# A change to a kernel

A Trainium2 kernel in raw Bass. Each change is traced through the code before it is run; then its result is given, and at the end why.

## The inputs

From the reference program:

~~~python
D_MODEL = 1024
BATCH = 1
SEQ = 128
DEPTH = 2
DEC_BATCH = 1
DEC_SEQ = 256
PAST_LEN = 128
GRID_W = 64
CHUNK = 128
EPS = 1e-6
A_GROUPS = 8
A_GROUP_DIM = 64
A_WIDTH = A_GROUPS * A_GROUP_DIM
B_HEADS = 8
B_QK_DIM = 64
B_V_DIM = 2 * B_QK_DIM
B_QK_WIDTH = B_HEADS * 2 * B_QK_DIM
B_WIDTH = B_HEADS * B_V_DIM
ROPE_THETA = 10000.0
ROPE_AXIS_DIM = B_QK_DIM // 2
ROPE_FREQS = ROPE_AXIS_DIM // 2
C_GROUPS = 4
C_GROUP_DIM = 128
C_WIDTH = C_GROUPS * C_GROUP_DIM
N_BRANCHES = 3
SPLIT_SIZES = (A_WIDTH, A_WIDTH, B_QK_WIDTH, B_QK_WIDTH, B_WIDTH, C_WIDTH, N_BRANCHES * D_MODEL)
IN_COLS = A_WIDTH * 2 + B_QK_WIDTH * 2 + B_WIDTH + C_WIDTH + N_BRANCHES * D_MODEL
N_EXPERTS = 16
N_EXPERT_GROUPS = 4
EXPERTS_PER_GROUP = N_EXPERTS // N_EXPERT_GROUPS
TOP_K = 2
D_EXPERT = 512
kernel_name = "hybrid_flow_prefix_diffattn_gmlp_fnet_moe"
_drawn_inputs = setup_inputs
def setup_inputs(seed: int = 0) -> dict:
    key = jax.random.key(seed)
    ks = iter(jax.random.split(key, 40))
    f32 = jnp.float32
    def nrm(shape, scale=1.0):
        return jax.random.normal(next(ks), shape, f32) * scale
    D = D_MODEL
    return {
        'x_prompt': nrm((BATCH, SEQ, D)),
        'x_sample': nrm((DEC_BATCH, DEC_SEQ, D)),
        'cache_k': nrm((DEC_BATCH, DEPTH, PAST_LEN, B_HEADS, 2 * B_QK_DIM)),
        'cache_v': nrm((DEC_BATCH, DEPTH, PAST_LEN, B_HEADS, B_V_DIM)),
        'c': nrm((DEC_BATCH, D)),
        'c_ctx': nrm((D,)),
        'w_mod': nrm((DEPTH, D, 6 * D), 0.1 * D ** -0.5),
        'b_mod': nrm((DEPTH, 6 * D), 0.02),
        'norm1_w': 1.0 + nrm((DEPTH, D), 0.02),
        'norm2_w': 1.0 + nrm((DEPTH, D), 0.02),
        'w_in': nrm((DEPTH, D, IN_COLS), D ** -0.5),
        'a_norm_w': 1.0 + nrm((DEPTH, A_WIDTH), 0.02),
        'a_w_s': nrm((DEPTH, A_GROUPS, CHUNK, CHUNK), CHUNK ** -0.5),
        'a_b_s': 1.0 + nrm((DEPTH, A_GROUPS, CHUNK), 0.1),
        'q_norm_w': 1.0 + nrm((DEPTH, B_QK_DIM), 0.02),
        'k_norm_w': 1.0 + nrm((DEPTH, B_QK_DIM), 0.02),
        'lambda_qk': nrm((DEPTH, 4, B_QK_DIM), 0.1),
        'subln_w': 1.0 + nrm((DEPTH, B_V_DIM), 0.02),
        'w_br_a': nrm((DEPTH, A_WIDTH, D), A_WIDTH ** -0.5),
        'w_br_b': nrm((DEPTH, B_WIDTH, D), B_WIDTH ** -0.5),
        'w_br_c': nrm((DEPTH, C_WIDTH, D), C_WIDTH ** -0.5),
        'w_out': nrm((DEPTH, D, D), D ** -0.5),
        'router_w': nrm((D, N_EXPERTS), D ** -0.5),
        'router_b': nrm((N_EXPERTS,), 0.01),
        'w_e_gate': nrm((DEPTH, N_EXPERTS, D, D_EXPERT), D ** -0.5),
        'w_e_up': nrm((DEPTH, N_EXPERTS, D, D_EXPERT), D ** -0.5),
        'w_e_down': nrm((DEPTH, N_EXPERTS, D_EXPERT, D), D_EXPERT ** -0.5),
    }
def setup_inputs(seed=0):
    import zlib
    import numpy as np
    out = dict(_drawn_inputs(seed))
    spreads = {}
    factors = {'cache_k': 3.346,
     'cache_v': 2.938,
     'norm1_w': 2.834,
     'norm2_w': 8.0,
     'a_norm_w': 8.0,
     'a_b_s': 8.0,
     'q_norm_w': 8.0,
     'k_norm_w': 2.8,
     'lambda_qk': 8.0,
     'subln_w': 8.0,
     'router_b': 6.254}
    for name, (base, spread) in spreads.items():
        noise = np.random.default_rng([zlib.crc32(name.encode()), seed]).standard_normal(out[name].shape)
        drawn = base * np.exp(spread * noise) if base else spread * noise
        out[name] = __import__('jax').numpy.asarray(drawn.astype(out[name].dtype))
    for name, factor in factors.items():
        out[name] = (out[name] * factor).astype(out[name].dtype)
    return out
~~~

## The kernel

This version passes the check below. Parts that the changes do not touch are left out, as marked.

~~~python
import math
import concourse.bass as bass
from concourse import mybir
F32 = mybir.dt.float32
F32R = mybir.dt.float32r
I32 = mybir.dt.int32
ACT = mybir.ActivationFunctionType
ALU = mybir.AluOpType
AX = mybir.AxisListType
P = 128
DEPTH = 2
D = 1024
NT = 3
T = NT * P
KD = D // P
# ... lines 16 to 21 left out
NE = 16
# ... lines 23 to 48 left out
for _name, _g, _s in BRANCHES[:2]:
    for _h in range(2):
        USES.append(("gate", _g, _h, 4))
        USES.append(("br", _name, _h, _s // 2))
USES += [("gate", BRANCHES[2][1], h, 4) for h in range(2)]
# ... lines 54 to 59 left out
def lay_stream():
# ... lines 61 to 68 left out
    for l in range(DEPTH):
        for i, n in enumerate(FIRST_ORDER if l == 0 else ()):
# ... lines 71 to 89 left out
PAIR_CHUNK = [c for c, (kind, _) in enumerate(CHUNKS) if kind == "pair"]
MOD_CHUNK = {which: c - 1 for c, (kind, which) in enumerate(CHUNKS) if kind == "mod"}
# ... lines 92 to 94 left out
MOD_COUNT = {(l, n, half): 2 * i + half + 1 for i, (l, n) in enumerate(BLOCKS) for half in range(2)}
def own_slot(l, n, half):
    if n in MOD_FRONT:
        return 4 + (MOD_AHEAD if l else FIRST_OWN).index((n, half)), l + 1
    if n in MOD_DENSE:
        return half, 5 * l + MOD_DENSE.index(n) + 1
# ... lines 101 to 108 left out
GATE_USES = [u for u, use in enumerate(USES) if use[0] == "gate"]
BR_USES = [u for u, use in enumerate(USES) if use[0] == "br"]
# ... lines 111 to 120 left out
AUX = R_YA + 4
R_YB = AUX
# ... lines 123 to 129 stand in the diff
PARTS_IN = ('gathered0', 'gathered1', 'parts_in2')
NO_TOKEN = 2 * T
COMBINED = 6
PER = dict(
# ... lines 134 to 143 left out
    qkT_acc=HEADS, qT_done=HEADS, kT_done=HEADS, score_acc=2 * HEADS, score_max=3 * HEADS,
    exp_done=3 * HEADS, diff_done=3 * HEADS, aT_acc=2 * HEADS, aT_copied=2 * HEADS,
# ... lines 146 to 152 stand in the diff
    comb_acc=COMBINED, comb_done=COMBINED, x_ready=NT,
    small_in=16 * 4, cache_in=16 * 2, kv_out=16 * 2, dft_in=16 * 3,
# ... lines 155 to 164 left out
def build(nc, io):
    sems = {}
    def sem(name):
        if name not in sems:
            sems[name] = nc.alloc_semaphore(name)
        return sems[name]
    def at(name, l, k):
        return l * PER[name] + CREDIT.get(name, 0) + k
    top = [(nc.sbuf_base + 63) // 64 * 64]
    def place(name, shape, dt, offset=None):
        size = 4 * math.prod(shape[1:])
        if offset is None:
            offset = top[0]
            top[0] += (size + 31) // 32 * 32
        return nc.alloc_sbuf_tensor_at(name, shape, dt, offset=offset)
# ... lines 180 to 183 left out
    x = place("x", [P, NT, D], F32)
# ... lines 185 to 197 left out
    gbc = place("gbc", [P, 2, 2, D], F32)
    side = gbc_at + 8 * D
# ... lines 200 to 202 left out
    merged = place("merged", [P, NT, D], F32, r_uv)
    xn = place("xn", [P, NT, D], F32, r_uv)
# ... lines 205 to 213 left out
    vv = place("vv", [P, NT, D], F32, r_vv)
# ... lines 215 to 220 left out
    junk = place("junk", [P, D], F32, r_yc)
    full = place("full", [P, 2, T], F32, r_yc + 4096)
    qsq = place("qsq", [P, D], F32, side + 4096)
# ... lines 224 to 242 left out
    h2 = place("h2", [P, NT, D], F32, r_qk)
    xg = place("xg", [P, 2, ROW], F32, r_qk + 12288)
    y = place("y", [P, NT, D], F32, r_vv)
# ... lines 246 to 248 left out
    oe_rows = [place("oe_row_even", [P, D], F32, r_ya), place("oe_row_odd", [P, D], F32, r_z)]
    y_second = [place("y_second0", [P, D], F32, gbc_at), place("y_second1", [P, D], F32, gbc_at + 4096),
                place("y_second2", [P, D], F32, r_z + 8192)]
    oes = [place("oe_even", [P, 2, D], F32R, r_ya), place("oe_odd", [P, 2, D], F32R, r_z)]
    oe = place("oe_over", [P, 2, D], F32R, r_ya + 8192)
    pickT1 = place("pickT_over", [P, NT, P], F32R, r_ya + 16384)
    eaT_last = place("eaT_last", [P, 2, 4, P], F32R, r_uv)
    sg = place("sg", [P, W], F32, r_kc)
    ae = place("ae", [P, W], F32, r_kc + 2048)
    rt = place("rt", [P, 8, 192], F32, r_z)
    ident = place("ident", [P, P], F32)
    tri = place("tri", [P, 2, P], F32, r_kc + 7168)
    iota = place("iota", [P, T], F32, r_f + 4096)
# ... lines 262 to 272 stand in the diff
    sel2 = place("sel2", [P, 2], F32)
    selb = place("selb", [P, 2, P], F32)
    rope0 = place("rope0", [P, 2, 2, P], F32, r_yc + 9216)
# ... lines 276 to 300 left out
    gate = place("gate", [P, NT, 2 * NE], F32)
    cnt = place("cnt", [P, 8], F32)
    flag = place("flag", [P, 2], I32)
    assert top[0] <= nc.sbuf_usable_end, (top[0], nc.sbuf_usable_end)
# ... lines 305 to 311 stand in the diff
    w_out = io["w_out"].rearrange("l k n -> (l k) n")
    w_br = {b: io["w_br_" + b].rearrange("l k n -> (l k) n") for b in "abc"}
    w_eg = io["w_e_gate"].rearrange("l e k n -> (l e k) n")
# ... lines 315 to 319 left out
        def link(self, ins):
            self.n += 1
            ins.then_inc(self.sem, 1)
            self.eng.wait_ge(self.sem, self.n)
# ... lines 324 to 342 left out
    def is_expert(e, n):
        return isinstance(e, int) and e == n
# ... lines 345 to 364 left out
    def sync_program(sp):
# ... lines 366 to 368 left out
        def load(c, src, row, col):
# ... lines 370 to 372 left out
            sp.dma_start(raw[:, c % RAW, :, :],
                         src[bass.ds(row, 2 * P), col:col + W].rearrange("(k p) n -> p k n", p=P)
                         ).then_inc(landed[c % RAW], 16)
        def load_mod(l, n, half):
            for i in range(2):
                load(MOD_CHUNK[l, n, half] + i, w_mod, l * D + half * W + 2 * P * i, n * W)
        def small_loads(l):
            rows = [(lamv[:, :, :], io["lambda_qk"][bass.ds(l, 1), :, :].broadcast_to([P, 4, DQ])),
                    (rope0[:, :, :, :], io["t_rope"]),
                    (anorm[:, :], io["a_norm_w"][bass.ds(l, 1), :].broadcast_to([P, W])),
                    (ws[:, :, :], io["a_w_s"][bass.ds(l, 1), :, :, :].rearrange("a g p q -> p (a g) q"))]
            for i, name in enumerate(("q_norm_w", "k_norm_w")):
                for m in range(MAPS):
                    sp.dma_start(qkn[:, i, m, :], io[name][bass.ds(l, 1), :].broadcast_to([P, DQ])
# ... lines 387 to 391 left out
        for i, n in enumerate(FIRST_ORDER):
# ... lines 393 to 399 left out
            for half in range(2):
                if in_own_buffer(0, n, half):
                    slot, _ = own_slot(0, n, half)
                    sp.dma_start(own[slot][:, :, :],
                                 w_mod[bass.ds(half * W, 4 * P), n * W:(n + 1) * W].rearrange("(k p) n -> p k n", p=P)
# ... lines 405 to 407 left out
        for l in range(DEPTH):
            p = DENSE0[l]
            for kind, which, half, pairs in USES:
                for k in range(pairs):
# ... lines 412 to 415 left out
                    if kind == "in":
                        load(c, w_in, l * D + 2 * P * k, which * W)
                    elif kind == "gate":
                        load(c, w_in, l * D + 2 * P * k, IN_COLS - 3 * D + which * D + half * W)
                    elif kind == "br":
                        load(c, w_br[which], l * pairs * 2 * P + 2 * P * k, half * W)
                    else:
                        load(c, w_out, l * D + 2 * P * k, half * W)
                    p += 1
                    i, odd = divmod(p - DENSE0[l] - CLEAR_AT, 2)
                    if 0 <= i < 6 and odd == 0:
                        sp.dma_start(part_rows[i * P:(i + 1) * P, :], io["t_zeros"].broadcast_to([P, D])).then_inc(sem("zeroed"), 16)
# ... lines 428 to 438 left out
            def load_up(e, i, q):
                place = expert_chunk(l, 0, q)[0]
                src = (w_eg, w_eu)[i // 4]
                sp.dma_start(raw[:, place, :, :],
                             src[bass.ds((l * NE + e) * D + i % 4 * 2 * P, 2 * P), :].rearrange("(p k) n -> p k n", k=2)
                             ).then_inc(landed[place], 16)
            def load_down(e, i, q):
                place = expert_chunk(l, 0, q)[0]
                if is_expert(e, NE - 1):
                    src = w_ed[bass.ds((l * NE + e) * W + i % 2 * 2 * P, 2 * P), i // 2 * W:(i // 2 + 1) * W].rearrange("(k p) n -> p k n", p=P)
                else:
                    src = w_ed[bass.ds((l * NE + e) * W + i * P, P), :].rearrange("p (k n) -> p k n", k=2)
# ... lines 451 to 458 left out
            def expert(e, k):
                last = is_expert(e, NE - 1)
# ... lines 461 to 467 left out
            def turn(e, b):
                for i in range(6):
                    sp.wait_ge(sem(f"over_dve{l}"), over_at("dve", e, b, OVER_DVE["pick"] if i == 0 else OVER_DVE[f"c{i - 1}"]))
                    src = (w_eg, w_eg, w_eu, w_eu, w_ed, w_ed)[i]
                    row = (l * NE + e) * (D if i < 4 else W) + (i % 2 * W if i < 4 else 0)
                    col = 0 if i < 4 else (i % 2) * W
                    sp.dma_start(raw[:, 0:2, :, :].rearrange("p c k n -> p (c k) n"), src[bass.ds(row, 4 * P), col:col + W].rearrange("(k p) n -> p k n", p=P)
# ... lines 475 to 481 left out
    def tensor_program(pe):
        T3 = ((0, 0), (0, 1), (1, 0))
        def mm3(out, act_hl, w_hl, start, stop):
            for n, (i, j) in enumerate(T3):
# ... lines 486 to 498 left out
        def mod_part(l, n, half, bank):
# ... lines 500 to 511 left out
            if n in GATES and half:
                pe.wait_ge(sem("brow_in"), 32 * (l + 1))
                last = pe.matmul(ps[0:32, bank, :], selb[0:1, 0, 0:32], brow[0:1, GATES.index(n), :], start=False, stop=True)
            last.then_inc(sem("mod_used"), 1)
        def turn_columns(l, n, slot, bank, at0):
            pe.wait_ge(sem("modrow_done"), BLOCKS.index((l, n)) + 1)
# ... lines 518 to 521 left out
        def spread_gate(l, n, slot, bank, g):
            if g == 0:
                pe.wait_ge(sem("modrow_done"), BLOCKS.index((l, n)) + 1)
            pe.matmul(ps[:, bank, :], selb[:, g, :], modrow[:, slot, :], start=True, stop=True
                      ).then_inc(sem("gate_acc"), 1)
        def gates_before(l, n, g):
            return 2 * GATE_BLOCKS.index((l, n)) + g
# ... lines 529 to 531 left out
        def block_part(blocks, n, half):
            i = [m for _, m in blocks].index(n)
            l = blocks[i][0]
            if i >= 2 and half == 0:
                pe.wait_ge(sem("modrow_done"), BLOCKS.index((l, n)) - 1)
            mod_part(l, n, half, i % 2)
        def block_columns(blocks, n):
            i = [m for _, m in blocks].index(n)
            turn_columns(blocks[i][0], n, i % 2, 5, 8 * n)
        def block_gate(blocks, n, g, bank=2):
            i = [m for _, m in blocks].index(n)
# ... lines 543 to 545 left out
        def front_columns(n):
            turn_columns(0, n, FIRST_ORDER.index(n) % 2, 5, 8 * n)
        for half in range(2):
# ... lines 549 to 558 left out
        for l in range(DEPTH):
# ... lines 560 to 587 left out
            def bank_free(prev, t):
                if prev < FIRST_BR:
                    pe.wait_ge(sem("in_evac"), at("in_evac", l, prev + 1))
                elif prev in GATE_USES:
                    pe.wait_ge(sem("gate_evac"), at("gate_evac", l, 3 * GATE_USES.index(prev) + t + 1))
                else:
                    pe.wait_ge(sem("br_evac"), at("br_evac", l, 3 * BR_USES.index(prev) + t + 1))
            def dense():
                p = DENSE0[l]
                for u, (kind, which, half, pairs) in enumerate(USES[:-1]):
# ... lines 598 to 671 left out
            def beside_dense(p):
# ... lines 673 to 698 left out
                elif p == 64:
                    mod_part(l, 5, 0, 7)
                    mod_part(l, 5, 1, 7)
                    pe.wait_ge(sem("gate_evac"), at("gate_evac", l, 3 * GATE_USES.index(AFTER) + 3))
# ... lines 703 to 829 left out
            for h in range(HEADS):
                if h and h % 2 == 0:
                    pump(2 if h == 4 else 1)
                if h < 2:
                    if h == 0:
                        pe.wait_ge(sem("modrow_done"), BLOCKS.index((l, 5)) + 1)
# ... lines 836 to 1090 left out
            for u, (t, half) in enumerate(LAST_UNITS):
                if t == 0:
                    pe.wait_ge(sem("out_ready"), at("out_ready", l, 2 + half))
                if LAST_BANKS[u] in LAST_BANKS[:u]:
                    pe.wait_ge(sem("comb_done"), at("comb_done", l, LAST_BANKS.index(LAST_BANKS[u]) + 1))
# ... lines 1096 to 1100 left out
    def scalar_program(act):
        chain = Chain(act, "act_chain")
        link = chain.link
# ... lines 1104 to 1128 left out
        def gate_row(l, n, bank, g):
            act.wait_ge(sem("gate_acc"), 2 * GATE_BLOCKS.index((l, n)) + g + 1)
            act.activation(gbc[:, n // 10, g, (n % 2) * W:(n % 2 + 1) * W], ps[:, bank, :], ACT.Copy
                           ).then_inc(sem("gate_done"), 1)
        def mod_columns(l, n, bank):
            act.wait_ge(sem("col_acc"), COL_BLOCKS.index((l, n)) + 1)
            o = 8 * (n - MOD_DENSE[0])
            act.activation(mcol[:, o:o + 8], ps[:, bank, 0:8], ACT.Copy).then_inc(sem("mcol_done"), 1)
        def block_row(blocks, n):
            i = [m for _, m in blocks].index(n)
            if i >= 2 and blocks[i - 2][1] not in GATES:
                act.wait_ge(sem("col_acc"), COL_BLOCKS.index(blocks[i - 2]) + 1)
# ... lines 1141 to 1159 left out
        for l in range(DEPTH):
# ... lines 1161 to 1236 left out
            def evac(u):
# ... lines 1238 to 1241 left out
                if kind == "gate":
                    n = GATE_USES.index(u)
# ... lines 1244 to 1283 left out
            if l == 0:
                act.wait_ge(sem("const_in"), 16 * N_CONST)
                act.wait_ge(sem("rw_zero"), 4)
                act.activation(tokens_r[:, :, :], tokens[:, :, :], ACT.Copy)
# ... lines 1288 to 1327 left out
            for dst, name in ((kc, "cache_k"), (vc, "cache_v")):
                act.dma_start(dst[:, :, :], io[name][0, bass.ds(l, 1), :, :, :].rearrange("a s h d -> s (a h) d")
# ... lines 1330 to 1360 left out
            act.dma_start(io["new_v"][0, bass.ds(l, 1), :, :, :].rearrange("a s h d -> s (a h) d"),
                          vv[:, 0, :].rearrange("p (h d) -> p h d", h=HEADS)).then_inc(sem("kv_out"), 16)
            act.wait_ge(sem("qk_normed"), at("qk_normed", l, 1))
            act.dma_start(io["new_k"][0, bass.ds(l, 1), :, :, :].rearrange("a s h d -> s (a h) d"),
# ... lines 1365 to 1420 left out
            for i in range(2):
                n = GATES[2 * i]
                act.dma_start(brow[0:1, 2 * i:2 * i + 2, :],
                              io["b_mod"][bass.ds(l, 1), n * W:(n + 2) * W].rearrange("a (n w) -> a n w", w=W)
# ... lines 1425 to 1482 left out
            def row_copy(i):
                t, half = i // 2, i % 2
                base = 6 if t == 1 else 2
                act.wait_ge(sem("back_acc"), at("back_acc", l, i + 1))
# ... lines 1487 to 1493 stand in the diff
            if more:
                block_row(blocks, 1)
# ... lines 1496 to 1511 left out
                block_row(blocks, 3)
            else:
# ... lines 1514 to 1521 stand in the diff
            else:
                gate_row(l, 11, 1, 1)
            def expert_hi(e, q):
                place, value = expert_chunk(l, e, q)
                act.wait_ge(landed[place], value)
                if isinstance(e, int) and e == 0 and q < RING:
                    act.wait_ge(sem("pair_used"), MOE0[l] - (MOE0[l] - 1 - q) % RING)
                elif not (isinstance(e, int) and e == 0 and q < RING_MOE):
# ... lines 1530 to 1539 left out
            def act_hi(count, dst=eaT):
                act.wait_ge(sem("eT_acc"), at("eT_acc", l, 1) + count)
                act.activation(dst[:, 0, :, :], ps[:, 0, :].rearrange("p (k n) -> p k n", k=4), ACT.Copy
                               ).then_inc(sem("eT_hi"), 1)
            def out_row(e, k):
                act.wait_ge(sem("pair_used"), used_at(l, e, HEAD + 11))
                if not (isinstance(e, int) and e < 2):
                    name = f"scattered{k % 2}"
                    act.wait_ge(sem(name), (e - k % 2) * 8 + at(name, l, 0))
                act.activation(oe_rows[k % 2][:, :].rearrange("p (b n) -> p b n", b=2), ps[:, 4:6, :], ACT.Identity,
                               scale=slot_gate[:, k % 4:k % 4 + 1]).then_inc(sem("out_hi"), 1)
            def out_hi(k, pair):
                act.wait_ge(sem("pair_used"), pair)
                act.wait_ge(sem("scattered0"), at("scattered0", l, 16 * LOOSE // 2))
                act.activation(oes[k % 2][:, 0, :].rearrange("p (b n) -> p b n", b=2), ps[:, 4:6, :], ACT.Identity,
                               scale=slot_gate[:, k % 4:k % 4 + 1]).then_inc(sem("out_hi"), 1)
            def expert(e, k):
                late = isinstance(e, int)
                if is_expert(e, NE - 1):
                    out_hi(k + 3, used_at(l, e, HEAD - 1))
                    return
                if not is_expert(e, 0):
                    out_row(e - 1, k + 3)
                expert_hi(e, 14)
                act_hi(e)
                for q in (15, 16, 17):
                    expert_hi(e, q)
                gate_part(e, used_at(l, e, HEAD + 3))
                expert_hi(e, 18)
                expert_hi(e, 19)
# ... lines 1570 to 1578 stand in the diff
            for half in range(2):
                act.wait_ge(sem("X_acc"), at("X_acc", l, 1 + half))
                act.activation(xeT[:, 0, 0, 4 * half:4 * half + 4, :], ps[:, 3 + half, :].rearrange("p (k n) -> p k n", k=4), ACT.Copy
# ... lines 1582 to 1597 left out
            for half in range(2):
                act.wait_ge(sem("pair_used"), used_at(l, NE - 1, HEAD + 1 + 2 * half))
                act.activation(oes[1][:, 0, half * W:(half + 1) * W], ps[:, 6 + half, :], ACT.Identity,
                               scale=slot_gate[:, k:k + 1]).then_inc(sem("out_hi"), 1)
# ... lines 1602 to 1627 left out
    def gpsimd_program(pool):
        def low_parts(first, end):
            for p in range(first, end):
                if LOW[p][0] == "lo_pool":
# ... lines 1632 to 1640 stand in the diff
        pool.memset(mask[:, NT, :], 0.0).then_inc(sem("rw_zero"), 1)
        for l in range(DEPTH):
            low_parts(DENSE0[l], MOE0[l])
            pool.dma_start(table_slots, no_token[:, :]).then_inc(sem("table"), 16)
            last_row = pool.to_reg(T - 1)
            last_slot = pool.to_reg(P * NE - 1)
            def fetch_rows(e, k):
                if e < PICKED:
                    pool.wait_ge(sem("idx_ready"), at("idx_ready", l, 1) + e)
                    index = slot_index[:, e:e + 1]
                else:
                    pool.wait_ge(sem("xe_ready"), at("xe_ready", l, e))
                    index = slot_table[:, e, 0:1]
# ... lines 1654 to 1663 stand in the diff
                                        oe_rows[k % 2][:, :], None,
                                        bounds_check=last_part, oob_is_err=False).then_inc(sem(name), 16)
            last_part = pool.to_reg(2 * T - 1)
# ... lines 1667 to 1669 left out
            pool.wait_ge(sem("table"), at("table", l, 16))
            pool.wait_ge(sem("slot_done"), at("slot_done", l, 2))
            for t in range(NT):
                for s in range(2):
                    pool.indirect_dma_start(table_rows[:, :],
                                            bass.IndirectOffsetOnAxis(ap=table_row[:, t, s:s + 1], axis=0),
                                            table_data[:, t, s, :], None,
                                            bounds_check=last_slot, oob_is_err=False).then_inc(sem("table"), 16)
            fetch_rows(2, 2)
            pool.wait_ge(sem("table"), at("table", l, 16 * (2 * NT + 1)))
            pool.dma_start(slot_table[:, :, :].rearrange("p e c -> p (e c)"), table_slots).then_inc(sem("table"), 16)
            pool.wait_ge(sem("table"), at("table", l, 16 * (2 * NT + 2)))
# ... lines 1682 to 1687 left out
            for t in range(NT):
                both = part_rows[2 * P * t:2 * P * (t + 1), :].rearrange("(p s) n -> p s n", s=2)
                for s, dst in enumerate((y[:, t, :], y_second[t][:, :])):
# ... lines 1691 to 1694 left out
    def vector_program(dve):
        chain = Chain(dve, "dve_chain")
        link = chain.link
# ... lines 1698 to 1712 left out
        def columns(l, i):
            if i == 0:
                dve.wait_ge(sem("col_acc"), COL_BLOCKS.index((l, 3)) + 1)
# ... lines 1716 to 1726 left out
        for l in range(DEPTH):
            def aux(r):
                return ps[:, 6 + r % 2, :]
            def tile_mean(n):
                t = n % NT
                dve.wait_ge(sem("sumsq"), at("sumsq", l, n + 1))
                if n < NT:
                    dve.tensor_scalar(st[:, 3 + t:4 + t], st[:, t:t + 1], 1.0 / D, EPS, ALU.mult, ALU.add
                                      ).then_inc(sem("meansq"), 1)
                else:
                    dve.tensor_scalar(st[:, 3 + t:4 + t], st[:, t:t + 1], st[:, 12 + t:13 + t], 1.0 / D, ALU.add, ALU.mult
# ... lines 1738 to 1743 left out
            def norm_cols(which, r0):
                def low(j):
                    dve.wait_ge(sem("hT_hi"), at("hT_hi", l, which * KD + j + 1))
                    dve.sem_inc(sem("aux_free"), 1)
                    dve.tensor_tensor(hTl[:, j, :], full[:, j % 2, :], hTh[:, j, :].bitcast(F32), ALU.subtract
# ... lines 1749 to 1766 left out
            def split_lo(out, hi_part, r, name, n, ready):
                dve.wait_ge(sem(name), at(name, l, n + 1))
                dve.tensor_tensor(out, aux(r)[:, 0:T], hi_part.bitcast(F32), ALU.subtract
# ... lines 1770 to 1789 left out
            dve.tensor_reduce(lam[:, 0:2], lamv[:, 0:4:2, :], AX.X, ALU.add).then_inc(sem("lam_dot"), 1)
# ... lines 1791 to 1801 left out
            def sums(s):
                three = slice(s * NT, (s + 1) * NT)
                for t in range(NT):
                    i = s * NT + t
                    dve.wait_ge(sem("qk_sumsq"), at("qk_sumsq", l, i + 1))
                    dve.tensor_reduce(qst[:, i, :], qsq[:, :].rearrange("p (n d) -> p n d", d=DQ), AX.X, ALU.add
# ... lines 1808 to 1866 left out
            link(dve.tensor_tensor(lam[:, 4:5], lam[:, 3:4], lam[:, 2:3], ALU.subtract))
            dve.tensor_tensor(lam[:, 5:6], lam[:, 4:5], laminit[:, l, 0:1], ALU.subtract
# ... lines 1869 to 1920 left out
            def maxima(h):
                for t in (1, 0, 2):
# ... lines 1923 to 1929 left out
                    link(dve.tensor_reduce(mx[:, t, :], src, AX.X, ALU.max))
# ... lines 1931 to 1957 left out
            for t in range(NT):
                dve.wait_ge(sem("o_sq"), at("o_sq", l, t + 1))
                dve.tensor_reduce(qst[:, t, 0:8], o_sq[:, t, :].rearrange("p (h d) -> p h d", h=HEADS), AX.X, ALU.add
# ... lines 1961 to 1971 left out
            for h in range(HEADS):
                r = R_YB + h
                dve.wait_ge(sem("yb_hi"), at("yb_hi", l, h + 1))
                dve.scalar_tensor_tensor(ybT[:, h, 1, :], aux(r)[:, 0:T], subc[:, 0:1], ybT[:, h, 0, :].bitcast(F32),
                                         ALU.mult, ALU.subtract).then_inc(sem("aux_free"), 1)
                dve.wait_ge(sem("aux_free"), at("aux_free", l, r + 1))
                dve.sem_inc(sem("yb_ready"), 1)
            def merged_lo(k):
                r = R_MERGED + k
                dve.wait_ge(sem("mT_hi"), at("mT_hi", l, k + 1))
                dve.scalar_tensor_tensor(mT[:, 1, k, :], aux(r)[:, 0:T], 0.5, mT[:, 0, k, :].bitcast(F32),
                                         ALU.mult, ALU.subtract).then_inc(sem("aux_free"), 1)
# ... lines 1984 to 2006 left out
            link(dve.tensor_scalar(st[:, 12:15], st[:, 12:15], D * EPS, None, ALU.add))
# ... lines 2008 to 2031 left out
            sb, selv, gt, eq = rt[:, 0, 0:48], rt[:, 1, 0:48], rt[:, 2, :], rt[:, 3, :]
            rank, pair, grank, wgt, den = rt[:, 4, 0:48], rt[:, 5, 0:12], rt[:, 5, 16:28], rt[:, 6, 0:48], rt[:, 7, 0:6]
            link(dve.tensor_tensor(sb.rearrange("p (t e) -> p t e", t=NT), s_r[:, :, :],
                                   rb[:, :].unsqueeze(1).to_broadcast([P, NT, NE]), ALU.add))
            def ranks(vals, out, n):
# ... lines 2037 to 2041 left out
                dve.tensor_tensor(gv, vj, vi, ALU.is_gt)
# ... lines 2043 to 2045 left out
                link(dve.tensor_reduce(out.rearrange("p (g i) -> p g i", i=EG), gv, AX.X, ALU.add))
# ... lines 2047 to 2049 left out
            link(dve.tensor_reduce(pair, wgt.rearrange("p (g i) -> p g i", i=EG), AX.X, ALU.add))
# ... lines 2051 to 2059 left out
            link(dve.tensor_reduce(sb.rearrange("p (g i) -> p g i", i=EG), g4, AX.X, ALU.add))
            link(dve.tensor_copy(gate[:, :, NE:2 * NE], sb.rearrange("p (t e) -> p t e", t=NT)))
            link(dve.tensor_tensor(wgt, s_r[:, :, :].rearrange("p t e -> p (t e)"), m48, ALU.mult))
            link(dve.tensor_reduce(den[:, 0:3], wgt.rearrange("p (t e) -> p t e", t=NT), AX.X, ALU.add))
            link(dve.reciprocal(den[:, 3:6], den[:, 0:3]))
            dve.tensor_tensor(gate[:, :, 0:NE], wgt.rearrange("p (t e) -> p t e", t=NT),
                              den[:, 3:6].unsqueeze(2).to_broadcast([P, NT, NE]), ALU.mult).then_inc(sem("gate_ready"), 1)
            dve.wait_ge(sem("gate_ready"), at("gate_ready", l, 1))
# ... lines 2068 to 2071 left out
            link(dve.tensor_reduce(cnt[:, 0:1], ps[:, 4, 48:64], AX.X, ALU.max))
            dve.tensor_scalar(flag[:, 0:1], cnt[:, 0:1], float(P - SLOT_BASE), None, ALU.is_gt).then_inc(sem("flag_ready"), 1)
            dve.sem_inc(sem("slot_done"), 1)
            def expert_lo(e, q):
                if q % PAIRS_EXPERT in POOL_Q:
                    return
                dve.wait_ge(sem("hi_done"), used_at(l, e, q))
                dve.tensor_tensor(wxl[:, q % RING_MOE, :, :], raw[:, expert_chunk(l, 0, q)[0], :, :],
                                  wxh[:, q % RING_MOE, :, :].bitcast(F32), ALU.subtract).then_inc(sem("lo_dve"), 1)
            def make_pick(e, k):
                for t in range(NT):
                    ins = dve.tensor_scalar(pick[:, k % 2, t, :], iota[:, 0:P], slot[:, t, bass.ds(e, 1)], None, ALU.is_equal)
                ins.then_inc(sem("pick_ready"), 1)
            def slot_rows(e, k, out):
                dve.wait_ge(sem("idx_acc"), at("idx_acc", l, 1) + e)
                dve.tensor_scalar(slot_index[:, k % 4:k % 4 + 1], out[:, 0:1], float(NO_TOKEN), None, ALU.add)
                dve.tensor_scalar(slot_token[:, k % 4, :], out, float(NO_TOKEN), None, ALU.add).then_inc(sem("idx_ready"), 1)
            def turned_pick(e, k):
                dve.wait_ge(sem("table"), at("table", l, 16 * (2 * NT + 2)))
                link(dve.tensor_copy(slot_token[:, k, 0:1], slot_table[:, e, 0:1]))
# ... lines 2092 to 2105 stand in the diff
                dve.wait_ge(sem("silu_done"), at("silu_done", l, 1) + count)
                dve.wait_ge(sem("pair_used"), pair)
                dve.tensor_tensor(ae[:, :], ps[:, 3, :], sg[:, :], ALU.mult).then_inc(sem("a_done"), 1)
            def act_lo(count, dst=eaT):
                dve.wait_ge(sem("eT_hi"), at("eT_hi", l, 1) + count)
                dve.tensor_tensor(dst[:, 1, :, :], ps[:, 0, :].rearrange("p (k n) -> p k n", k=4),
                                  dst[:, 0, :, :].bitcast(F32), ALU.subtract).then_inc(sem("eT_ready"), 1)
            def out_lo(count, k):
                dve.wait_ge(sem("out_hi"), at("out_hi", l, 1) + count)
                dve.scalar_tensor_tensor(oes[k % 2][:, 1, :].rearrange("p (b n) -> p b n", b=2), ps[:, 4:6, :],
                                         slot_gate[:, k % 4:k % 4 + 1],
                                         oes[k % 2][:, 0, :].bitcast(F32).rearrange("p (b n) -> p b n", b=2),
                                         ALU.mult, ALU.subtract).then_inc(sem("out_ready"), 1)
            def expert(e, k):
                late = isinstance(e, int)
                more_picks = not (late and e + 3 >= NE)
                if is_expert(e, NE - 1):
                    out_lo(e - 1, k + 3)
# ... lines 2124 to 2129 stand in the diff
                for q in range(17, 20):
                    expert_lo(e, q)
                if not (late and e + 2 >= NE):
                    rows_lo(e + 2, k + 2, at("xe_hi", l, 4) + e)
# ... lines 2134 to 2145 stand in the diff
            make_pick(0, 0)
            make_pick(1, 1)
            slot_rows(0, 0, ps[:, 6, 0:2])
            slot_rows(1, 1, ps[:, 7, 0:2])
# ... lines 2150 to 2160 stand in the diff
            link(dve.tensor_reduce(rt[:, 3, 3:6], second3, AX.X, ALU.add))
            dve.tensor_tensor(table_row[:, :, 0], rt[:, 3, 0:3], rt[:, 3, 3:6], ALU.subtract)
            link(dve.tensor_copy(table_row[:, :, 1], rt[:, 3, 3:6]))
            dve.sem_inc(sem("slot_done"), 1)
            if l + 1 < DEPTH:
                columns(l + 1, 0)
# ... lines 2167 to 2174 stand in the diff
                expert_lo(0, 1 + half)
            expert_lo(0, 3)
            expert_lo(0, 4)
            slot_rows(2, 2, ps[:, 0, 0:2])
            for q in range(5, 9):
                expert_lo(0, q)
            rows_lo(1, 1, at("xe_hi", l, 3))
            gated(0, used_at(l, 0, 7))
            for q in range(9, 14):
                expert_lo(0, q)
# ... lines 2185 to 2190 left out
            def turn(e, b):
# ... lines 2192 to 2196 left out
                def chunk(i):
                    wait_act(OVER_ACT[f"c{i}"])
                    dve.tensor_tensor(wl[:, 0:2, :, :], raw[:, 0:2, :, :],
                                      wh[:, 0:2, :, :].bitcast(F32), ALU.subtract
                                      ).then_inc(over_dve, 1)
                dve.tensor_scalar(cnt[:, 2:5], slot[:, :, bass.ds(e, 1)].rearrange("p t a -> p (t a)"),
                                  float(-P * b), None, ALU.add).then_inc(sem(f"over_col{l}"), 1)
                dve.tensor_copy(cnt[:, 5:8], gate[:, :, bass.ds(e, 1)].rearrange("p t a -> p (t a)")
# ... lines 2205 to 2210 left out
                dve.tensor_tensor(xeT1[:, 1, :, :], ps[:, 0:2, :].rearrange("p b (k n) -> p (b k) n", k=4),
                                  xeT1[:, 0, :, :].bitcast(F32), ALU.subtract).then_inc(over_dve, 1)
# ... lines 2213 to 2218 left out
                dve.tensor_tensor(ae[:, :], ps[:, 3, :], sg[:, :], ALU.mult).then_inc(over_dve, 1)
                wait_act(OVER_ACT["a_hi"])
                dve.tensor_tensor(eaT[:, 1, :, :], ps[:, 5, :].rearrange("p (k n) -> p k n", k=4),
                                  eaT[:, 0, :, :].bitcast(F32), ALU.subtract).then_inc(over_dve, 1)
# ... lines 2223 to 2225 left out
                dve.tensor_tensor(oe[:, 1, :].rearrange("p (b n) -> p b n", b=2), ps[:, 0:2, :],
                                  oe[:, 0, :].bitcast(F32).rearrange("p (b n) -> p b n", b=2), ALU.subtract
# ... lines 2228 to 2238 left out
            def last_lo(half):
                dve.wait_ge(sem("out_hi"), at("out_hi", l, NE + half))
                cols = slice(half * W, (half + 1) * W)
                dve.scalar_tensor_tensor(oes[1][:, 1, cols], ps[:, 6 + half, :], slot_gate[:, k:k + 1],
                                         oes[1][:, 0, cols].bitcast(F32), ALU.mult, ALU.subtract).then_inc(sem("out_ready"), 1)
# ... lines 2244 to 2246 left out
            for u, (t, half) in enumerate(LAST_UNITS):
# ... lines 2248 to 2259 left out
    o_sq = place("o_sq", [P, NT, D], F32, r_z)
# ... lines 2261 to 2288 left out
def tables():
# ... lines 2290 to 2295 left out
    t["t_tokens"] = np.stack([(s * np.arange(T, dtype=f) - NO_TOKEN).reshape(NT, P).T for s in (1, 2)], 2).copy()
    t["t_zeros"] = np.zeros((1, D), f)
# ... lines 2298 to 2323 left out
def kernel(**inputs):
# ... lines 2325 to 2332 left out
    for name, a in arrays.items():
        io[name] = nc.dram_tensor(name, a.shape, F32, kind="ExternalInput").ap()
    for name, shape in _OUTS:
        io[name] = nc.dram_tensor(name, shape, F32, kind="ExternalOutput").ap()
# ... lines 2337 to 2339 left out
~~~

## The check

Each version is built for the chip and then run in the instruction-level simulator with its race detector on. The run must end, and the outputs must be finite and agree with the reference within bounds. A version can fail by a data race, a semaphore race, a deadlock, NaN or inf, wrong values, a read of memory that it has not written, or a refusal by the build. The simulator fills memory that was never written with NaN and refuses most reads of bytes that still belong to an earlier tile. The race detector takes semaphore waits and drains, with what follows from them, as order. Queue order serves between TensorE's matmuls and transposes, except in the row-tile case below; on another engine it does not order a compute instruction's write after an earlier compute instruction's read, whatever the distance. It also counts as data races, when nothing orders them, two engines on one PSUM bank and 32-partition quadrant, reads included; two matmuls from different row tiles of one tiling mode into one bank and quadrant; and two Pool instructions in which different Q7 cores both read or both write the same 16 partitions, the cores being counted from each operand's start partition. A wait on an engine's compute instruction covers its earlier compute instructions. Most reads of SBUF or PSUM bytes last written under another tensor's name are refused, padding included.

## Change 1, to the kernel above

~~~diff
--- before.py
+++ after.py
@@ -123,7 +123,7 @@
 R_MERGED = R_YB + HEADS
 R_NORM2 = R_MERGED + KD
 AUX_ROUNDS = R_NORM2
-ROW = D + 2 * NE
+ROW = D
 CLEAR_AT = 20
 LOOSE = NE - 2
 PICKED = 3
@@ -146,7 +146,7 @@
     o_acc=HEADS, o_copied=HEADS, o_sq=NT, o_summed=NT, o_meansq=1, o_root=1, o_normed=1,
     yb_hi=HEADS, yb_ready=HEADS, merged_done=6, mT_hi=KD, mT_ready=KD, x_mid=NT,
     logit_acc=1, logit_copied=1, score_done=1, mask_done=1, slot_acc=1, slot_done=2, flag_ready=1,
-    h2_copied=NT, h2_out=16 * (NT + 1), gate_ready=1,
+    h2_copied=NT, h2_out=16 * NT, gate_ready=1,
     pick_ready=PICKED, idx_acc=PICKED, idx_ready=PICKED, table=16 * (2 * NT + 2), pickT_ready=2, scattered0=16 * LOOSE // 2, scattered1=16 * LOOSE // 2, zeroed=16 * 6, parts_in2=16 * 2, parts_added=NT, X_acc=NE + 1, xe_hi=NE + 1, xe_ready=NE + 1,
     gathered0=16 * NE // 2 + 32, gathered1=16 * NE // 2 + 32, silu_done=NE,
     a_done=NE, eT_acc=NE, eT_hi=NE, eT_ready=NE, out_hi=NE + 1, out_ready=3,
@@ -262,11 +262,10 @@
     tokens = place("tokens", [P, NT, 2], F32, r_yc + 11264)
     tokens_r = place("tokens_r", [P, NT, 2], F32R)
     slot_token = place("slot_token", [P, 4, 2], F32)
-    slot_dest = place("slot_dest", [P, 4], I32)
-    slot_table = place("slot_table", [P, NE, 2], I32)
-    no_token = place("no_token", [P, NE * 2], I32)
+    slot_table = place("slot_table", [P, NE, 4], I32)
+    no_token = place("no_token", [P, NE * 4], I32)
     table_row = place("table_row", [P, NT, 2], I32)
-    table_data = place("table_data", [P, NT, 2, 2], I32)
+    table_data = place("table_data", [P, NT, 2, 4], I32)
     slot_index = place("slot_index", [P, 4], I32)
     slot_gate = place("slot_gate", [P, 4], F32)
     rank_tri = place("rank_tri", [P, EG, EG], F32)
@@ -305,7 +304,7 @@
     ps = nc.alloc_psum_tensor("ps", [P, 8, W], F32)
     h2_rows = nc.dram_tensor("h2_rows", (T, ROW), F32).ap()
     part_rows = nc.dram_tensor("part_rows", (2 * T, D), F32).ap()
-    table_rows = nc.dram_tensor("table_rows", (P * NE, 2), I32).ap()
+    table_rows = nc.dram_tensor("table_rows", (P * NE, 4), I32).ap()
     table_slots = table_rows.rearrange("(p e) c -> p (e c)", e=NE)
     w_mod = io["w_mod"].rearrange("l k n -> (l k) n")
     w_in = io["w_in"].rearrange("l k n -> (l k) n")
@@ -1487,7 +1486,7 @@
                 act.activation(h2[:, t, half * W:(half + 1) * W], ps[:, base + half, :], ACT.Copy).then_inc(sem("row_copied"), 1)
                 if half:
                     act.wait_ge(sem("row_copied"), at("row_copied", l, i + 1))
-                    act.dma_start(h2_rows[t * P:(t + 1) * P, 0:D], h2[:, t, :]).then_inc(sem("h2_out"), 16)
+                    act.dma_start(h2_rows[t * P:(t + 1) * P, :], h2[:, t, :]).then_inc(sem("h2_out"), 16)
             tile_front(0)
             block_row(blocks, 0 if more else 10)
             tile_front(1)
@@ -1514,8 +1513,6 @@
                 gate_row(l, 11, 1, 0)
             row_copy(4)
             row_copy(5)
-            act.wait_ge(sem("gate_ready"), at("gate_ready", l, 1))
-            act.dma_start(h2_rows[:, D:ROW].rearrange("(t p) e -> p t e", p=P), gate[:, :, :]).then_inc(sem("h2_out"), 16)
             if more:
                 block_row(blocks, 10)
                 gate_row(l, 10, 2, 0)
@@ -1570,9 +1567,9 @@
                 if not (late and e + 2 >= NE):
                     rows_hi(at("X_acc", l, 4) + e, k + 2)
                 for q in range(20, 24 if is_expert(e, NE - 2) else 26):
+                    if is_expert(e, NE - 2) and q == 22:
+                        act_hi(NE - 1, eaT_last)
                     expert_hi(e, q)
-                if is_expert(e, NE - 2):
-                    act_hi(NE - 1, eaT_last)
             expert_hi(0, 0)
             if more:
                 gate_row(l, 10, 2, 1)
@@ -1632,9 +1629,9 @@
                     pool.wait_ge(sem("hi_done"), p + 1)
                     pool.tensor_tensor(wl[:, p % RING, :, :], raw[:, PAIR_CHUNK[p] % RAW, :, :],
                                        wh[:, p % RING, :, :].bitcast(F32), ALU.subtract).then_inc(sem("lo_pool"), 1)
-        pool.memset(ae[:, 0:2 * NE], float(NO_TOKEN)).then_inc(sem("rw_zero"), 1)
+        pool.memset(ae[:, 0:4 * NE], float(NO_TOKEN)).then_inc(sem("rw_zero"), 1)
         pool.wait_ge(sem("rw_zero"), 1)
-        pool.tensor_copy(no_token[:, :], ae[:, 0:2 * NE]).then_inc(sem("rw_zero"), 1)
+        pool.tensor_copy(no_token[:, :], ae[:, 0:4 * NE]).then_inc(sem("rw_zero"), 1)
         pool.wait_ge(sem("rw_zero"), 2)
         pool.memset(cs[:, :, :], 0.0).then_inc(sem("cs_zero"), 1)
         pool.memset(rw32[:, :, :], 0.0).then_inc(sem("rw_zero"), 1)
@@ -1654,10 +1651,10 @@
                 pool.indirect_dma_start(xg[:, k % 2, :], None, h2_rows[:, :],
                                         bass.IndirectOffsetOnAxis(ap=index, axis=0),
                                         bounds_check=last_row, oob_is_err=False).then_inc(sem(f"gathered{k % 2}"), 16)
-            pool.wait_ge(sem("h2_out"), at("h2_out", l, 16 * (NT + 1)))
+            pool.wait_ge(sem("h2_out"), at("h2_out", l, 16 * NT))
             def scatter_rows(e, k):
                 name = f"scattered{k % 2}"
-                index = slot_dest[:, e:e + 1] if e < PICKED else slot_table[:, e, 1:2]
+                index = slot_table[:, e, 1:2]
                 pool.wait_ge(sem("out_hi"), at("out_hi", l, 1) + e)
                 pool.indirect_dma_start(part_rows[:, :],
                                         bass.IndirectOffsetOnAxis(ap=index, axis=0),
@@ -2092,14 +2089,11 @@
                 dve.tensor_scalar(pickT[:, k % 2, :, :].rearrange("p t n -> p (t n)"), iota[:, :], slot_token[:, k, 0:1], None,
                                   ALU.is_equal).then_inc(sem("pickT_ready"), 1)
             def own_gate(e, k):
-                dve.tensor_copy(slot_gate[:, k % 4:k % 4 + 1], xg[:, k % 2, bass.ds(e + D, 1)])
-                if not (isinstance(e, int) and e < PICKED):
-                    return
-                dve.tensor_scalar(slot_dest[:, k % 4:k % 4 + 1], xg[:, k % 2, bass.ds(e + (D + NE), 1)], 0.5,
-                                  slot_token[:, k % 4, 1:2], ALU.is_gt, ALU.add)
+                dve.tensor_copy(slot_gate[:, k % 4:k % 4 + 1], slot_table[:, bass.ds(e, 1), 2:3].rearrange("p a b -> p (a b)").bitcast(F32))
             def rows_lo(e, k, count):
                 dve.wait_ge(sem("xe_hi"), count)
-                own_gate(e, k)
+                if not is_expert(e, 1):
+                    own_gate(e, k)
                 dve.tensor_tensor(xeT[:, k % 2, 1, :, :], ps[:, 0:2, :].rearrange("p b (k n) -> p (b k) n", n=P),
                                   xeT[:, k % 2, 0, :, :].bitcast(F32), ALU.subtract).then_inc(sem("xe_ready"), 1)
             def gated(count, pair):
@@ -2124,6 +2118,10 @@
                     turned_pick(e, k)
                     return
                 expert_lo(e, 14)
+                if is_expert(e, 0):
+                    dve.wait_ge(sem("table"), at("table", l, 16 * (2 * NT + 2)))
+                    own_gate(0, 0)
+                    own_gate(1, 1)
                 act_lo(e)
                 expert_lo(e, 15)
                 expert_lo(e, 16)
@@ -2134,12 +2132,12 @@
                 expert_lo(e, 20)
                 gated(e + 1, used_at(l, e, HEAD + 7))
                 expert_lo(e, 21)
+                for q in range(22, 24 if is_expert(e, NE - 2) else 26):
+                    if is_expert(e, NE - 2) and q == 22:
+                        act_lo(NE - 1, eaT_last)
+                    expert_lo(e, q)
                 if is_expert(e, NE - 2):
                     turned_pick(e, k)
-                for q in range(22, 24 if is_expert(e, NE - 2) else 26):
-                    expert_lo(e, q)
-                if is_expert(e, NE - 2):
-                    act_lo(NE - 1, eaT_last)
             dve.wait_ge(sem("flag_ready"), at("flag_ready", l, 1))
             dve.wait_ge(sem("slot_done"), at("slot_done", l, 1))
             dve.wait_ge(sem("iota_in"), 16 * (l + 1))
@@ -2150,11 +2148,18 @@
             make_pick(2, 2)
             if l == 0:
                 for s in range(2):
+                    dve.tensor_scalar(table_data[:, :, s, 3], tokens_r[:, :, 0].bitcast(F32), float(NO_TOKEN), None, ALU.add)
                     dve.tensor_scalar(table_data[:, :, s, 0], tokens_r[:, :, 0].bitcast(F32), float(NO_TOKEN), None, ALU.add)
                     dve.tensor_scalar(table_data[:, :, s, 1], tokens_r[:, :, 1].bitcast(F32), float(NO_TOKEN + s), None, ALU.add)
             place3, first3, second3 = [rt[:, i, 0:48].rearrange("p (t e) -> p t e", t=NT) for i in range(3)]
             link(dve.scalar_tensor_tensor(place3, slot[:, :, :], float(NE), iota[:, 0:NE].unsqueeze(1).to_broadcast([P, NT, NE]),
                                           ALU.mult, ALU.add))
+            gate_2nd = rt[:, 4, 0:48].rearrange("p (t e) -> p t e", t=NT)
+            gate_1st = rt[:, 5, 0:48].rearrange("p (t e) -> p t e", t=NT)
+            link(dve.tensor_tensor(gate_2nd, gate[:, :, 0:NE], gate[:, :, NE:2 * NE], ALU.mult))
+            link(dve.tensor_tensor(gate_1st, gate[:, :, 0:NE], gate_2nd, ALU.subtract))
+            for s, g in enumerate((gate_1st, gate_2nd)):
+                link(dve.tensor_reduce(table_data[:, :, s, 2].bitcast(F32), g, AX.X, ALU.add))
             link(dve.tensor_tensor(first3, place3, mask[:, 0:NT, :], ALU.mult))
             link(dve.tensor_tensor(second3, first3, gate[:, :, NE:2 * NE], ALU.mult))
             link(dve.tensor_reduce(rt[:, 3, 0:3], first3, AX.X, ALU.add))
@@ -2167,8 +2172,6 @@
             expert_lo(0, 0)
             for half in range(2):
                 dve.wait_ge(sem("xe_hi"), at("xe_hi", l, 1 + half))
-                if half == 0:
-                    own_gate(0, 0)
                 s = slice(4 * half, 4 * half + 4)
                 dve.tensor_tensor(xeT[:, 0, 1, s, :], ps[:, 3 + half, :].rearrange("p (k n) -> p k n", k=4),
                                   xeT[:, 0, 0, s, :].bitcast(F32), ALU.subtract).then_inc(sem("xe_ready"), 1)
~~~

### Trace

1. The hunks in order.
- `ROW` shrinks from 1056 to 1024, and `xg` and `h2_rows` with it.
- `PER["h2_out"]` goes from 64 to 48.
- `slot_dest` is removed; `slot_table`, `no_token`, `table_data` and `table_rows` widen from 2 to 4 words an entry.
- The `h2` store names the whole row.
- ScalarE loses the `gate_ready` wait and the DMA of `gate`.
- ScalarE, e = 14: `act_hi(NE - 1, eaT_last)` moves before q = 22.
- Pool: the memset and copy cover 64 columns of `ae`; the `h2_out` wait drops to 48; every `scatter_rows` call indexes `slot_table[:, e, 1:2]`.
- VectorE: `own_gate` reads `slot_table` column 2; `rows_lo` skips it for expert 1; `expert(0)` waits on `table`, then writes both gates.
- VectorE, e = 14: `act_lo` moves before q = 22, `turned_pick` after the loop.
- `table_data` column 3 is filled at l = 0, column 2 in every layer, through `rt` rows 4 and 5.
- The early `own_gate(0, 0)` is removed.

2. `h2_out` count. Three stores add 16 each: 48 a layer. Pool waits for 48, then 96 (plus any credit), the full counts. With the `gate_ready` wait gone, ScalarE's printed lines no longer read `gate`. The count agrees.

3. Filler. `ae` is `[P, W]` and 64 columns fit. `rw_zero` keeps its four increments, matching `act.wait_ge(sem("rw_zero"), 4)`. An empty slot holds integer 768 in column 2; read as float it is a finite subnormal. Its scatter index 768 exceeds `last_part` = 767 and is skipped. The `table` semaphore still counts 16 + 96 + 16 = 128.

4. `table_data`. Column 3 is written at l = 0, so the six table scatters read written bytes. Column 2 is the first or second gate: `gate_2nd` multiplies by the second-pick flag, as `second3` does. Each new instruction is linked, and the linked `tensor_copy` into `table_row` covers them before `slot_done` reaches 2, which Pool awaits. Do rows 4 and 5 of `rt` still have readers? Their earlier VectorE readers precede `dve.wait_ge(sem("gate_ready"), ...)`, which covers them. At l = 1 the rewrite of column 2 follows VectorE's own l = 0 wait for `table` = 128. The reduce writes fp32 into SBUF at 4-byte offsets, a legal operand. Nothing is open here.

5. Scatter index for e < 3. Pool waits for `table` = 128 after reloading `slot_table`. The lines that call `scatter_rows` are left out. Independently, its `out_hi` wait follows `out_row(0)`, which step 6 places after VectorE's `table` wait. Column 1 holds 2·token + s, since (2·token − 768) + 768 + s.

6. `own_gate(0, 0)` and `own_gate(1, 1)` write slots 0 and 1 of `slot_gate`. The reader `out_row(0, ...)` runs in ScalarE's `expert(1)`. In `expert(0)` ScalarE passes `rows_hi` for expert 2 and `gate_part`; VectorE runs the two copies, then `act_lo(0)` increments `eT_ready`. `out_row` waits for `pair_used` at `used_at(l, 0, HEAD + 11)`, the down projection, which consumes the `eaT` low half. TensorE's wait on `eT_ready` is left out; the increment itself sits after both copies and covers them. Later trips: e = 0 writes slot 2, e = 1 slot 3, e = 2 slot 0 for expert 4, after its `xe_hi` wait, which follows `out_row(0)` on ScalarE. That position is unchanged.

7. Can the new `table` wait close a cycle? Pool reaches 128 after `fetch_rows(2, 2)`, which waits for `idx_ready` count 3. VectorE gives that in `slot_rows(2, 2, ...)`, before the expert loop. `slot_done` = 2 also comes earlier. The wait can be met.

8. The reorder at e = 14, deadlock. Before, ScalarE ran `expert_hi` 22 and 23, then `act_hi(15)`. Now it waits for `eT_acc` count 16 before q = 22. Does TensorE need pairs 22 or 23 before the transpose of expert 15's activations? The trip pattern: `act_hi(e)` follows q = 14 and precedes q = 15. `gate_part` waits at HEAD + 3, `gated(e + 1)` at HEAD + 7, `out_row` at HEAD + 11. An expert has 12 pairs (8 up, 4 down); the prologue's `gated(0, used_at(l, 0, 7))` ends the first 8. Each trip thus uses 8 up pairs of e + 1, then 4 down pairs of e. With HEAD = 8, trip 14 uses pairs 8 to 15 for up and 16 to 19 for expert 14's down; pairs 20 to 23 are expert 15's down, agreeing with the loop ending at 24. Pairs 22 and 23 multiply `eaT_last`, so they come after the transpose. The value of HEAD and TensorE's lines are left out. `gated(15)` on VectorE, which feeds the transpose, still precedes `act_lo`. On the printed lines no cycle forms.

9. Does the move lose an order on bank 0 or on `eaT_last`? `act_hi` keeps its `eT_acc` wait and `act_lo` its `eT_hi` wait, so TensorE, ScalarE and VectorE touch `ps[:, 0, :]` in sequence. At e = 14 `rows_lo` and `rows_hi` are skipped (16 ≥ 16), so banks 0 and 1 have no neighbour. `act_lo` now precedes `expert_lo` 22 and 23, which touch only `wxl`, `raw` and `wxh`.

10. `turned_pick(14, k)` moves later. It writes `slot_token` and `pickT`, and increments `pickT_ready` to 1. Its successor is now `expert(15)`: `out_lo(14)`, a left-out line, then `turned_pick(15)`. The two increments come from one engine, in the same order. Its `link` orders the copy before the compare. Formerly `eT_ready` count 16 covered it; consumers still have `pickT_ready`. Does TensorE need it before pairs 22 and 23 are split? `expert_lo(22)` waits for `hi_done`, which ScalarE gives after `landed` and a ring wait on `pair_used` for an earlier pair; `pickT` serves the final combine, after `out_ready`. No printed wait points back.

11. The removed `gate` DMA also ordered nothing that remains: the gathers from `h2_rows` need only the three row stores. `xg` shrinks to 8192 bytes at a fixed offset. SBUF growth is 128 + 128 + 64 − 32 = 288 bytes; the total cannot be formed.

12. Weighing. Counts agree, every new read has a writer under its name, and the values routed through column 2 equal the gates formerly gathered. The riskiest new access is `own_gate(0, 0)` reading `slot_table` column 2; it is closed by `dve.wait_ge(sem("table"), at("table", l, 16 * (2 * NT + 2)))`, and its write is covered by `eT_ready`. Remaining doubt lies in the e = 14 reorder, where TensorE's lines are left out. The forecast is a pass.

Verdict before the run: it passes the check (chance of passing: 77 in 100).

### Result

The version passed the check.

## Why change 1 passed

A near version read memory that it had not written, or went out of bounds:

~~~text
RuntimeError: Attempt to read data for sbuf tensor table_data_134 (id: 91) accessed memory that's partially uninitialized
~~~

From that version to this one:

~~~diff
--- before.py
+++ after.py
@@ -1568,7 +1568,7 @@
                     rows_hi(at("X_acc", l, 4) + e, k + 2)
                 for q in range(20, 24 if is_expert(e, NE - 2) else 26):
+                    if is_expert(e, NE - 2) and q == 22:
+                        act_hi(NE - 1, eaT_last)
                     expert_hi(e, q)
-                if is_expert(e, NE - 2):
-                    act_hi(NE - 1, eaT_last)
             expert_hi(0, 0)
             if more:
@@ -2133,10 +2133,10 @@
                 gated(e + 1, used_at(l, e, HEAD + 7))
                 expert_lo(e, 21)
+                for q in range(22, 24 if is_expert(e, NE - 2) else 26):
+                    if is_expert(e, NE - 2) and q == 22:
+                        act_lo(NE - 1, eaT_last)
+                    expert_lo(e, q)
                 if is_expert(e, NE - 2):
                     turned_pick(e, k)
-                for q in range(22, 24 if is_expert(e, NE - 2) else 26):
-                    expert_lo(e, q)
-                if is_expert(e, NE - 2):
-                    act_lo(NE - 1, eaT_last)
             dve.wait_ge(sem("flag_ready"), at("flag_ready", l, 1))
             dve.wait_ge(sem("slot_done"), at("slot_done", l, 1))
@@ -2149,4 +2149,5 @@
             if l == 0:
                 for s in range(2):
+                    dve.tensor_scalar(table_data[:, :, s, 3], tokens_r[:, :, 0].bitcast(F32), float(NO_TOKEN), None, ALU.add)
                     dve.tensor_scalar(table_data[:, :, s, 0], tokens_r[:, :, 0].bitcast(F32), float(NO_TOKEN), None, ALU.add)
                     dve.tensor_scalar(table_data[:, :, s, 1], tokens_r[:, :, 1].bitcast(F32), float(NO_TOKEN + s), None, ALU.add)
~~~

The change widens `table_data` from `[P, NT, 2, 2]` to `[P, NT, 2, 4]`, and Pool's six table scatters a layer read each entry whole as `table_data[:, t, s, :]`. In the kernel before the change, the two `l == 0` fills wrote both words of an entry. Now words 0 and 1 keep those fills, and word 2 comes from the `tensor_reduce` of `gate_1st` and `gate_2nd`. Word 3 has one printed writer: `dve.tensor_scalar(table_data[:, :, s, 3], tokens_r[:, :, 0].bitcast(F32), float(NO_TOKEN), None, ALU.add)`. It carries no `link`. The later linked VectorE instructions cover it, and `dve.sem_inc(sem("slot_done"), 1)` follows them; Pool waits for `at("slot_done", l, 2)` before scattering.

The near version lacks that line and stopped on "Attempt to read data for sbuf tensor table_data_134 (id: 91) accessed memory that's partially uninitialized". The message names the tensor, not the reader; the reader is likely the table scatter. The deciding rule comes from the message: every byte that a DMA reads of an SBUF tensor must have been written, used or not. The printed indexed reads of `slot_table` take columns 0, 1 and 2, so the unwritten word would likely not change an output on a chip (not run).

The trace in hindsight. The forecast was right. Step 4 decided it: "Column 3 is written at l = 0, so the six table scatters read written bytes". Step 12 named another access as riskiest.

Step 4, "Each new instruction is linked", is false: the column 3 fill has no `link`; later links cover it. Step 11, "128 + 128 + 64 − 32 = 288", is false: `table_data` grows from 64 padded bytes to 96, so 128 + 128 + 32 − 32 = 256.

Step 10, "a left-out line", is false: the printed `out_lo(e - 1, k + 3)` is followed directly by lines 2124 to 2129, which stand in the diff and begin with `turned_pick(e, k)`, so no line is missing there.

Step 5 rested on left-out Pool lines, steps 6 and 10 on left-out TensorE lines, and step 8 also on a guessed `HEAD` = 8. The pass settles the e = 14 reorder, in the simulator, and the space total, in the build.

To carry over. When a table entry is widened and a DMA copies the entry whole, list every word of the new width and find its writer before the first copy, the unused padding word included.
